# A change to a kernel

A Trainium2 kernel in Tile. Each change is traced through the code before it is run; then its result is given, and at the end why.

## The inputs

From the reference program:

~~~python
D_MODEL = 1024
BATCH = 1
SEQ = 256
DEPTH = 1
DEC_BATCH = 1
DEC_SEQ = 2048
PAST_LEN = 128
D_MIX = D_MODEL
HEAD_DIM = 64
N_Q_HEADS = (D_MIX // 2) // HEAD_DIM
N_KV_HEADS = 2
Q_PER_KV = N_Q_HEADS // N_KV_HEADS
D_ATTN = N_Q_HEADS * HEAD_DIM
D_KV = N_KV_HEADS * HEAD_DIM
D_LRU = D_MIX - D_ATTN
N_LRU_BLOCKS = 8
LRU_BLOCK = D_LRU // N_LRU_BLOCKS
LRU_C = 8.0
CONV_W = 4
CONV_PAD = (2, 1)
D_IN = D_ATTN + 2 * D_KV + 2 * D_LRU
D_FF = 4 * D_MODEL
GRID_W = 64
ROPE_HALF = HEAD_DIM // 2
ROPE_THETA = 10000.0
Q_BLOCK = 128
EPS = 1e-6
kernel_name = "hymba_rglru_axial_gqa_encoder"
_drawn_inputs = setup_inputs
def setup_inputs(seed: int = 0) -> dict:
    key = jax.random.key(seed)
    ks = jax.random.split(key, 20)
    f32 = jnp.float32
    def nrm(k, shape, scale):
        return jax.random.normal(k, shape, f32) * scale
    a0 = jax.random.uniform(ks[12], (DEPTH, 2, D_LRU), f32, minval=0.9, maxval=0.999)
    return {
        "x_prompt": nrm(ks[0], (BATCH, SEQ, D_MODEL), 1.0),
        "x_sample": nrm(ks[1], (DEC_BATCH, DEC_SEQ, D_MODEL), 1.0),
        "norm_mix_g": 1.0 + nrm(ks[2], (DEPTH, D_MODEL), 0.02),
        "w_in": nrm(ks[3], (DEPTH, D_MODEL, D_IN), D_MODEL ** -0.5),
        "q_norm_g": 1.0 + nrm(ks[4], (DEPTH, HEAD_DIM), 0.02),
        "k_norm_g": 1.0 + nrm(ks[5], (DEPTH, HEAD_DIM), 0.02),
        "conv_w": nrm(ks[6], (DEPTH, CONV_W, D_LRU), CONV_W ** -0.5),
        "conv_b": nrm(ks[7], (DEPTH, D_LRU), 0.01),
        "lru_wa": nrm(ks[8], (DEPTH, 2, N_LRU_BLOCKS, LRU_BLOCK, LRU_BLOCK), LRU_BLOCK ** -0.5),
        "lru_ba": nrm(ks[9], (DEPTH, 2, D_LRU), 0.01),
        "lru_wx": nrm(ks[10], (DEPTH, 2, N_LRU_BLOCKS, LRU_BLOCK, LRU_BLOCK), LRU_BLOCK ** -0.5),
        "lru_bx": nrm(ks[11], (DEPTH, 2, D_LRU), 0.01),
        "lru_lambda": jnp.log(a0) - jnp.log1p(-a0),
        "w_out": nrm(ks[13], (DEPTH, D_MIX, D_MODEL), D_MIX ** -0.5),
        "norm_mlp_g": 1.0 + nrm(ks[14], (DEPTH, D_MODEL), 0.02),
        "w_up": nrm(ks[15], (DEPTH, D_MODEL, D_FF), D_MODEL ** -0.5),
        "w_down": nrm(ks[16], (DEPTH, D_FF, D_MODEL), D_FF ** -0.5),
        "norm_final_g": 1.0 + nrm(ks[17], (D_MODEL,), 0.02),
    }
def setup_inputs(seed=0):
    import zlib
    import numpy as np
    out = dict(_drawn_inputs(seed))
    spreads = {}
    factors = {'norm_mix_g': 4.647,
     'q_norm_g': 8.0,
     'k_norm_g': 8.0,
     'lru_ba': 36.691,
     'lru_bx': 33.948,
     'norm_mlp_g': 10.885,
     'norm_final_g': 8.213,
     'conv_b': 6.241}
    for name, (base, spread) in spreads.items():
        noise = np.random.default_rng([zlib.crc32(name.encode()), seed]).standard_normal(out[name].shape)
        drawn = base * np.exp(spread * noise) if base else spread * noise
        out[name] = __import__('jax').numpy.asarray(drawn.astype(out[name].dtype))
    for name, factor in factors.items():
        out[name] = (out[name] * factor).astype(out[name].dtype)
    return out
~~~

## The kernel

This version passes the check below. Parts that the changes do not touch are left out, as marked.

~~~python
import itertools
import math
from contextlib import ExitStack
import numpy as np
import concourse.bass as bass
import concourse.tile as tile
from concourse import mybir
from concourse._compat import with_exitstack
from concourse.masks import make_identity
F32 = mybir.dt.float32
FR = mybir.dt.float32r
AF = mybir.ActivationFunctionType
ALU = mybir.AluOpType
AX = mybir.AxisListType
PSUM = bass.MemoryType.PSUM
P = 128
D = 1024
KC = D // P
SEQ = 256
DEC = 2048
T = SEQ + DEC
NT = 512
EPS = 1e-6
NFF = 32
G = 4
NG = NFF // G
NORM_AT = 9
EVERY = 5
LRU_EVERY = 1
EVAC = 300
ORDER_S = [6, 0, 2, 7, 13, 12, 8, 4, 1, 3, 11, 5, 9, 10]
ORDER_T = [4, 5, 0, 6, 1, 10, 8, 2, 11, 7, 3, 12, 9, 13]
AHEAD = [4, 3, 3]
WBUFS = [3, 3, 3]
POOL_SUB = 3
PA_AT = [1, 1]
PA_END = 12
SWAP16 = [(i + 16) % 32 for i in range(32)]
V_GMIX, V_GMLP, V_GFIN = 0, 8, 16
V_QG, V_QGS, V_KG, V_KGS = 24, 25, 26, 27
V_CW, V_CB = 28, 44
V_BA, V_BX, V_LAM = 48, 56, 64
NV = 72
def f32(ap):
    return ap.bitcast(F32)
class Ticks:
    def __init__(self):
        self.active = []
    def spawn(self, g):
        self.active.append(g)
        return g
    def tick(self):
        for g in list(self.active):
            if next(g, self) is self:
                self.active.remove(g)
    def drain(self):
        while self.active:
            self.tick()
@with_exitstack
def trunk(ctx, tc, xT, w_in, w_out, w_up, w_down, vecs, wa, wx, cos, sin, outT):
    nc = tc.nc
    mm = nc.tensor.matmul
# ... lines 63 to 69 left out
    store = nc.sync.dma_start
    def loadr(out, src):
        load(f32(out), src)
    ticks = Ticks()
    tick, spawn = ticks.tick, ticks.spawn
    const = ctx.enter_context(tc.tile_pool(name="const", bufs=1))
    dram = ctx.enter_context(tc.tile_pool(name="dram", bufs=1, space=bass.MemoryType.DRAM))
    def dtile(shape, name):
        return dram.tile(shape, F32, name=name, tag=name)
    def ctile(shape, name, dt=F32):
        return const.tile(shape, dt, name=name, tag=name)
    vec = ctile([P, NV], "vec")
    load(vec, vecs)
    def vcol(i):
        return vec[:, i:i + 1]
    eps = ctile([P, 1], "eps")
    nc.vector.memset(eps, EPS)
    ident = ctile([P, P], "ident")
    make_identity(nc, ident)
    ones_d = ctile([P, P], "ones_d")
    nc.vector.memset(ones_d, 1.0 / D)
    segs = [("p", 0, SEQ)] + [(f"s{i}", SEQ + NT * i, NT) for i in range(4)]
    k_d = {r: dtile([2, P, n], f"k_d{r}") for r, n in (("p", SEQ), ("s", DEC))}
    v_d = {r: dtile([P, n // P, 2, P], f"v_d{r}") for r, n in (("p", SEQ), ("s", DEC))}
    q_d = {r: dtile([4, 2, P, n], f"q_d{r}") for r, _, n in segs}
    a_d = {r: dtile([4, 2, P, n], f"a_d{r}") for r, _, n in segs}
    r_d = {r: dtile([4, 2, P, n], f"r_d{r}") for r, n in (("p", SEQ), ("s", DEC))}
    gel_d = {r: dtile([4, P, n], f"gel_d{r}") for r, n in (("p", SEQ), ("s", DEC))}
    sp_d = [[dtile([P, DEC], f"sp{i}_d{c}") for i in range(3)] for c in range(4)]
    x2_d = {r: dtile([8, P, n], f"x2_d{r}") for r, _, n in segs}
    class WStream:
        def __init__(self, pool, srcs, saved, ahead, bufs, copy, sub):
            self.pool, self.srcs, self.ahead, self.copy, self.sub = pool, srcs, ahead, copy, sub
            self.saved = saved
            self.bufs = dict(zip(("wf", "wh", "wl"), bufs))
            self.at = [0, 0, 0]
            self.f, self.h, self.l = {}, {}, {}
            self.kept = {}
        def _tile(self, tag, dt, i):
            return self.pool.tile([P, 512], dt, tag=tag, name=f"{tag}_{i}", bufs=self.bufs[tag])
        def load(self, end):
            while self.at[0] < end:
                i = self.at[0]
                hi, _, first = self.saved[i]
                if first or hi is None:
                    self.f[i] = self._tile("wf", F32, i)
                    load(self.f[i], self.srcs[i])
                self.at[0] += 1
        def advance(self, now):
            self.load(min(now + self.ahead[0], len(self.srcs)))
            for st, a in list(enumerate(self.ahead))[1:]:
                while self.at[st] < min(now + a, len(self.srcs)):
                    i = self.at[st]
# ... lines 123 to 127 left out
                    if st == 1:
# ... lines 129 to 133 left out
                        else:
                            loadr(tile_, hi)
                    else:
                        self.l[i] = tile_
# ... lines 138 to 141 left out
                        else:
                            loadr(tile_, lo)
                    self.at[st] += 1
        def __getitem__(self, ik):
            i, k = ik
            s = slice(P * k, P * k + P)
            return self.h[i][:, s], self.l[i][:, s]
    def faster(g, every):
        for i, _ in enumerate(g):
            if i % (every + 1) != every:
                yield
    def evac(dst, src):
        with tc.high_priority(offset=EVAC):
            act(dst, src, AF.Copy)
    def halves(src):
        return [src[:, 0:512], src[:, 512:1024]]
    def mm3(ps, wh, wl, xh, xl, first, last):
        mm(ps, wh, xh, start=first, stop=False)
        mm(ps, wh, xl, start=False, stop=False)
        mm(ps, wl, xh, start=False, stop=last)
    def rsqrt_newton(ps, r, w, mul):
        act(r, ps, AF.Abs_reciprocal_sqrt, bias=eps)
        mul(w, r, r, op=ALU.mult)
        stt(out=w, in0=ps, scalar=EPS, in1=w, op0=ALU.add, op1=ALU.mult)
        stt(out=r, in0=w, scalar=3.0, in1=r, op0=ALU.subtract, op1=ALU.mult)
# ... lines 167 to 170 left out
    for _ in segs:
# ... lines 172 to 175 left out
    for key in keys:
# ... lines 177 to 188 left out
        saved.append((*scratch[key], first))
    nb = (len(srcs) - n1) // len(segs)
    wp = ctx.enter_context(tc.tile_pool(name="w", bufs=1))
    ws = WStream(wp, srcs, saved, AHEAD, WBUFS, lambda i: nc.vector.tensor_copy if i < n1 else nc.scalar.copy,
                 lambda i: gtt if n1 <= i < n1 + nb and i % POOL_SUB else tt)
    ps_m = ctx.enter_context(tc.tile_pool(name="psm", bufs=1, space=PSUM))
    banks = [itertools.cycle(("m0", "m1", "m2"))]
    def mm_tile(name):
        return ps_m.tile([P, NT], F32, tag=next(banks[0]), name=name)
    half = []
    for i in range(2):
        o = ctile([P, P], f"ones_{i}", FR)
        nc.vector.memset(f32(o), 0.0)
        nc.vector.memset(f32(o[:, 64 * i:64 * i + 64]), 1.0)
        half.append(o)
    gfin = ctile([P, 8], "gfin")
    cbuf = ctile([P, 1], "cbuf")
    right = ctx.enter_context(ExitStack())
    def load_keys(r, k1, k2, o, n):
        for k, i in ((k1[0:64], 0), (k1[64:128], 1), (k2[0:64], 0)):
            loadr(k[:, :, o:o + n], k_d[r][i, :, o:o + n].rearrange("(a p) n -> p a n", a=2))
    def load_cat(r, t0, n, up):
        cat = []
        for i in range(4):
            c4 = up.tile([P, G, n], FR, tag=f"u{i % 2}", name=f"cat{i}")
            src = a_d[r][:, i] if i < 2 else r_d["p" if r == "p" else "s"][:, i - 2, :, t0:t0 + n]
            loadr(c4, src.rearrange("c p n -> p c n"))
            cat.append(c4)
        return cat
    with ExitStack() as c1:
        hp = c1.enter_context(tc.tile_pool(name="h1", bufs=2))
        cp = c1.enter_context(tc.tile_pool(name="c1", bufs=1))
        xs_ = right.enter_context(ExitStack())
        xp = xs_.enter_context(tc.tile_pool(name="x1", bufs=KC, side="right"))
        sb = c1.enter_context(tc.tile_pool(name="s1", bufs=1))
        sl = c1.enter_context(tc.tile_pool(name="sl1", bufs=2))
        lr = c1.enter_context(tc.tile_pool(name="lru", bufs=1))
        ps_a = c1.enter_context(tc.tile_pool(name="psa1", bufs=1, space=PSUM))
        ps_g = c1.enter_context(tc.tile_pool(name="psg1", bufs=3, space=PSUM))
        ones_h = cp.tile([P, P], F32, name="ones_h")
        nc.vector.memset(ones_h, 0.0)
        nc.vector.memset(ones_h[0:64, 0:64], 1.0 / 64)
        nc.vector.memset(ones_h[64:128, 64:128], 1.0 / 64)
        def load_x(t0, n, tag):
            xs = []
            for k in range(KC):
                x = xp.tile([P, NT], F32, tag=tag, name="x")
                load(x[:, :n], xT[k * P:(k + 1) * P, t0:t0 + n])
                xs.append(x)
            return xs
        def norm1(xs, n):
            ps = ps_a.tile([P, 2, NT], F32, tag="st", name="ps_n")
            if n == SEQ:
                for k in range(KC):
                    s = xs[k][:, SEQ:2 * SEQ]
                    act(s, xs[k][:, :n], AF.Square)
                    mm(ps[:, 0, :n], ones_d, s, start=k == 0, stop=k == KC - 1)
            else:
                yield from norm_acc(xs, n, ps)
            yield
            r = sb.tile([P, NT], F32, tag="acc", name="r1")
            w = sb.tile([P, NT], F32, tag="sq", name="w1")
# ... lines 251 to 259 left out
        def norm1_split(xs, n, out, r=None):
# ... lines 261 to 263 left out
            hh = hp.tile([P, KC, NT], FR, tag="hh", name="hh")
            hl = hp.tile([P, KC, NT], FR, tag="hl", name="hl")
            out.append((hh, hl))
            for k in range(KC):
                x = xs[k]
                if r is not None:
                    tt(x[:, :n], x[:, :n], r[:, :n], op=ALU.mult)
                act(hh[:, k, :n], x[:, :n], AF.Identity, scale=vcol(V_GMIX + k))
                stt(out=hl[:, k, :n], in0=x[:, :n], scalar=vcol(V_GMIX + k), in1=f32(hh[:, k, :n]),
                    op0=ALU.mult, op1=ALU.subtract)
        def norm_acc(xs, n, ps):
            acc = sb.tile([P, NT], F32, tag="acc", name="acc")
            for k in range(KC):
# ... lines 277 to 279 left out
                else:
                    s = sb.tile([P, NT], F32, tag="sq", name="sq")
                    act(s[:, :n], x[:, :n], AF.Square)
                    gtt(acc[:, :n], acc[:, :n], s[:, :n], op=ALU.add)
                if k % 2:
                    yield
            mm(ps[:, 0, :n], ones_d, acc[:, :n], start=True, stop=True)
        sets = [0, 1]
        xs_p = load_x(0, SEQ, "xa")
        ws.load(AHEAD[0])
        h_p = []
        def enter_p():
            r = yield from norm1(xs_p, SEQ)
            yield from norm1_split(xs_p, SEQ, h_p, r)
        for _ in enter_p():
            pass
        CUT = 1022
# ... lines 297 to 301 left out
        ts(lt[0], lam, -1.0, None, op0=ALU.mult)
        tt(lt[1], lt[0], lam, op=ALU.max)
        act(lt[1], lt[1], AF.Exp, scale=-1.0 / 16)
        for _ in range(4):
            tt(lt[1], lt[1], lt[1], op=ALU.mult)
        ts(lt[2], lt[1], 2.0, None, op0=ALU.add)
        nc.vector.reciprocal(lt[2], lt[2])
        tt(lt[1], lt[1], lt[2], op=ALU.mult)
        tt(lt[2], lt[1], lt[1], op=ALU.mult)
# ... lines 311 to 314 left out
        tt(lt[3], lt[3], lt[1], op=ALU.mult)
        ts(lt[4], lt[0], 0.0, None, op0=ALU.max)
        stt(out=lt[4], in0=lt[3], scalar=2.0, in1=lt[4], op0=ALU.mult, op1=ALU.add)
        ts(hrate, lt[4], -4.0, None, op0=ALU.mult)
# ... lines 319 to 325 left out
        def load_gates(c):
            wgf = sl.tile([P, 512], F32, tag="gz", name="wgf", bufs=2).rearrange("p (g d n) -> p g d n", g=2, d=2)
            nc.vector.memset(wgf, 0.0)
            for g, src in enumerate((wa, wx)):
                for b in range(2):
                    store(wgf[64 * b:64 * b + 64, g, :, 64 * b:64 * b + 64],
                          src[:, 2 * c + b].rearrange("d i o -> i d o"))
            wgh = cp.tile([P, 2, 2, P], FR, tag="wgh", name="wgh", bufs=2)
            act(wgh, wgf, AF.Copy)
            wgl = cp.tile([P, 2, 2, P], FR, tag="wgl", name="wgl", bufs=2)
            tt(wgl, wgf, f32(wgh), op=ALU.subtract)
            return wgh, wgl
        def project(i, h, n):
            ps = mm_tile("ps_in")
            for k in range(KC):
                mm3(ps[:, :n], *ws[2 * i + k // 4, k % 4], h[0][:, k, :n], h[1][:, k, :n], k == 0, k == KC - 1)
                if k == 3:
                    tick()
            tick()
            return ps
        def do_gelu(dst, n, ps):
            y = sl.tile([P, NT], F32, tag="gy", name="gy", bufs=2)
            z = sl.tile([P, NT], F32, tag="gz", name="gz", bufs=2)
# ... lines 349 to 353 left out
            yield
            act(z[:, :n], z[:, :n], AF.Tanh, scale=math.sqrt(2.0 / math.pi))
            yield
            stt(out=z[:, :n], in0=z[:, :n], scalar=1.0, in1=y[:, :n], op0=ALU.add, op1=ALU.mult)
            store(dst, z[:, :n])
        def do_qk(q, g, n, m, pos, outs):
            ps = ps_a.tile([P, 2, NT], F32, tag="st", name="ps_q")
            pf = ps.rearrange("p a n -> p (a n)")[:, :n]
            for o in range(0, n, NT):
                w = min(NT, n - o)
                s = sb.tile([P, NT], F32, tag="b", name="qs", bufs=3)
                act(s[:, :w], q[:, o:o + w], AF.Square)
                mm(pf[:, o:o + w], ones_h, s[:, :w], start=True, stop=True)
            yield
            r = sb.tile([P, 1024], F32, tag="r", name="rq")
            act(r[:, :n], pf, AF.Abs_reciprocal_sqrt, bias=eps)
            for o in range(0, n, NT):
                w = min(NT, n - o)
                sw = sb.tile([P, NT], F32, tag="b", name="qsw", bufs=3)
                qq = q[:, o:o + w]
                nc.vector.stream_shuffle(sw[:, :w], qq, SWAP16)
                p0, pw = pos + (o if m > SEQ else 0), min(m, w)
                ct = sb.tile([P, NT], F32, tag="ct", name="ct")
                sn = sb.tile([P, NT], F32, tag="sn", name="sn")
# ... lines 378 to 384 left out
                t = sb.tile([P, NT], F32, tag="b", name="wq", bufs=3)
# ... lines 386 to 391 left out
                for oo, ww, dh, dl in outs:
                    if oo < o or oo >= o + w:
                        continue
                    qh = sl.tile([P, NT], FR, tag="xh", name="qh", bufs=2)
                    act(qh[:, :ww], q[:, oo:oo + ww], AF.Copy)
                    ql = sl.tile([P, NT], FR, tag="xl", name="ql", bufs=2)
                    tt(ql[:, :ww], q[:, oo:oo + ww], f32(qh[:, :ww]), op=ALU.subtract)
                    store(dh, f32(qh[:, :ww]))
                    store(dl, f32(ql[:, :ww]))
                yield
        def do_v(r, t0, n, ps):
            v = sl.tile([P, NT], F32, tag="gy", name="v", bufs=2)
            evac(v[:, :n], ps[:, :n])
            yield
            pt = ps_g.tile([P, NT], F32, tag="g", name="pt")
# ... lines 407 to 410 left out
            for o in range(0, n // P, 2):
                vt = sl.tile([P, NT], FR, tag="xh", name="vt", bufs=2)
                vv = vt.rearrange("p (i k f) -> p i k f", i=2, k=2)
                for kv in range(2):
                    src = p4[:, o:o + 2, 64 * kv:64 * kv + 64]
                    hi = vv[:, :, kv, 64 - 64 * kv:128 - 64 * kv]
                    act(hi, src, AF.Copy)
                    tt(vv[:, :, kv, 64 * kv:64 * kv + 64], src, f32(hi), op=ALU.subtract)
                store(v_d[r][:, t0 // P + o:t0 // P + o + 2], f32(vv))
                yield
        def lru_gates(gates, xb, xc, gt, o, m, c):
            act(xc[:, o:o + m], xb[:, 0:m], AF.Identity, scale=vcol(V_CW + 4 * c), bias=vcol(V_CB + c))
            for j in range(1, 4):
                stt(out=xc[:, o:o + m], in0=xb[:, j:j + m], scalar=vcol(V_CW + 4 * c + j),
                    in1=xc[:, o:o + m], op0=ALU.mult, op1=ALU.add)
            xh = sl.tile([P, NT], FR, tag="xh", name="xh", bufs=2)
            act(xh[:, :m], xc[:, o:o + m], AF.Copy)
            xl = sl.tile([P, NT], FR, tag="xl", name="xl", bufs=2)
            gtt(xl[:, :m], xc[:, o:o + m], f32(xh[:, :m]), op=ALU.subtract)
            yield
            for d in range(2):
                for g in range(2):
                    ps = ps_g.tile([P, NT], F32, tag="g", name="ps_g")
                    mm3(ps[:, :m], gates[0][:, g, d, :], gates[1][:, g, d, :], xh[:, :m], xl[:, :m], True, True)
                    gi = 8 * g + 4 * d + c
                    act(gt[g][d][:, o:o + m], ps[:, :m], AF.Tanh, scale=0.5, bias=hba[:, gi:gi + 1])
                yield
        gate_w = {}
        LW = 1026
        convs = {}
        def lru(pieces, groups, w, done, gen):
            xc, af, ab, vf, vb = [lr.tile([P, LW], F32, tag=t, name=t) for t in ("xc", "af", "ab", "vf", "vb")]
            s2 = lr.tile([P, 2, LW], F32, tag="s2", name="s2")
# ... lines 444 to 457 left out
            for (a, s, v, d) in ((af, sf, vf, 0), (ab, sb_, vb, 1)):
                for (o, m, c, _) in groups:
                    q = slice(4 * d + c, 4 * d + c + 1)
                    act(s[:, o:o + m], a[:, o:o + m], AF.Tanh, scale=qrate[:, q], bias=qrate[:, q])
                    act(a[:, o:o + m], a[:, o:o + m], AF.Exp, scale=hrate[:, q], bias=hrate[:, q])
                stt(out=v[:, :w], in0=v[:, :w], scalar=1.0, in1=xc[:, :w], op0=ALU.add, op1=ALU.mult)
            yield
            act(s2[:, :, :w], s2[:, :, :w], AF.Sqrt, scale=0.25)
            for (a, s, v) in ((af, sf, vf), (ab, sb_, vb)):
                stt(out=s[:, :w], in0=a[:, :w], scalar=1.0, in1=s[:, :w], op0=ALU.add, op1=ALU.mult)
# ... lines 468 to 473 left out
        def lru_prompt(xb):
            done = []
            yield from lru([(xb[:, c, :], SEQ * c, SEQ, c) for c in range(4)],
                           [(SEQ * c, SEQ, c, None) for c in range(4)], 4 * SEQ, done, 0)
            while len(gelus["p"]) < 4 or any(g in ticks.active for g in gelus["p"]):
                yield
            for c in range(4):
                ge = sb.tile([P, NT], F32, tag="b", name="ge", bufs=3)
                load(ge[:, :SEQ], gel_d["p"][c])
                lru_out(sl, r_d["p"][c], ge[:, :SEQ], *[t[:, SEQ * c:SEQ * c + SEQ] for t in done], 0.0)
                yield
        def lru_sample(c, xb, hf, gen):
            gate_w.pop(c, None)
            mine = cuts[2:] if hf else cuts[:2]
            t0 = mine[0][0]
            n = sum(m for _, m in mine)
            done = []
            yield from lru([(xb[:, o - t0:], o - t0, m, c) for o, m in mine],
                           [(0, n, c, cfw[:, c:c + 1] if hf else None)], n, done, gen)
            if hf == 0:
                nc.vector.tensor_copy(cfw[:, c:c + 1], done[2][:, n - 1:n])
            for d, t in zip(sp_d[c], done):
                store(d[:, t0:t0 + n], t[:, :n])
        def lru_out(pool, dst, ge, ab, ub, hf, init):
            w = ge.shape[1]
            scan(ub[:, ::-1], ab[:, ::-1], ub[:, ::-1], init, op0=ALU.mult, op1=ALU.add)
            gtt(hf, hf, ub, op=ALU.add)
            stt(out=hf, in0=hf, scalar=0.5, in1=ge, op0=ALU.mult, op1=ALU.mult)
            rh = pool.tile([P, NT], FR, tag="xh", name="rh", bufs=2)
            act(rh[:, :w], hf, AF.Copy)
            rl = pool.tile([P, NT], FR, tag="xl", name="rl", bufs=2)
            tt(rl[:, :w], hf, f32(rh[:, :w]), op=ALU.subtract)
            store(dst[0], f32(rh[:, :w]))
            store(dst[1], f32(rl[:, :w]))
        def attention_p(heads):
            def xa(name, dt=FR):
                return xp.tile([P, NT], dt, tag="xa", name=name)
            k1, k2, vv = [xp.tile([P, NT], FR, tag="xb", name=t) for t in ("k1p", "k2p", "vvp")]
            vv = vv.rearrange("p (c a n) -> p c a n", a=2, n=P)
            k1, k2 = [t.rearrange("p (a n) -> p a n", a=2) for t in (k1, k2)]
            load_keys("p", k1, k2, 0, SEQ)
            nc.gpsimd.memset(f32(k2[64:65]), 1.0)
            loadr(vv, v_d["p"])
            yield
            for j in heads:
                o_sb = xp.tile([P, NT], F32, tag="xb", name="osbp")
                accs = []
                for kv in range(2):
                    rows = slice(64 * kv, 64 * kv + 64)
                    other = slice(64 - 64 * kv, 128 - 64 * kv)
                    qd, ql = xa("qdp"), xa("qlp")[0:65]
                    for t, i in ((qd[0:64], 0), (qd[64:128], 0), (ql[0:64], 1)):
                        loadr(t.rearrange("p (j n) -> p j n", j=2), q_d["p"][j:j + 2, i, rows, :].rearrange("j p n -> p j n"))
                    yield
                    mx = sb.tile([P, 4], F32, tag="mxp", name="mxp", bufs=2)
                    for i in range(0, 4, 2):
                        s = ps_m.tile([P, NT], F32, tag="m2", name="s_mxp")
                        for e in range(2):
                            mm(s[:, e * SEQ:(e + 1) * SEQ], qd[:, (i + e) * P:(i + e + 1) * P], k1[:, kv, :],
                               start=True, stop=True)
                        nc.vector.tensor_reduce(mx[:, i:i + 2], s.rearrange("p (e n) -> p e n", e=2), axis=AX.X, op=ALU.max)
                    yield
                    pm = ps_m.tile([P, NT], F32, tag="m2", name="pmp")
                    for i in range(4):
                        nc.tensor.transpose(pm[0:1, i * P:(i + 1) * P], mx[:, i:i + 1], ident)
                    act(ql[64:65, :], pm[0:1, :], AF.Copy, scale=-1.0)
                    yield
                    pfs, parts = [], []
                    for c in range(2):
                        ks = slice(c * P, (c + 1) * P)
                        s = ps_m.tile([P, NT], F32, tag="m2", name="s_tp")
                        mm(s, k1[:, kv, ks], qd, start=True, stop=False)
                        mm(s, k2[0:65, kv, ks], ql, start=False, stop=True)
                        pf = xa("pfp", F32)
                        act(pf, s, AF.Exp)
                        ph = xa("php")
                        act(ph, pf, AF.Copy)
                        pl = xa("plp")
                        tt(pl, pf, f32(ph), op=ALU.subtract)
# ... lines 553 to 556 left out
                    po = ps_m.tile([P, NT], F32, tag="m2", name="pop")
                    for i, (c, t) in enumerate(parts):
                        mm(po, vv[:, c, kv, :], t, start=i == 0, stop=i == 3)
                    sh = xa("shp", F32)
                    act(sh[rows, :], po[other, :], AF.Copy)
                    tt(o_sb[rows, :], po[rows, :], sh[rows, :], op=ALU.add)
                    ah, al = [xp.tile([P, NT], FR, tag="xb", name=t) for t in ("ahp", "alp")]
                    act(ah, pfs[1], AF.Copy)
                    tt(al, pfs[1], f32(ah), op=ALU.subtract)
                    accs += [(half[kv], ah), (half[kv], al)]
                    yield
                pden = ps_m.tile([P, NT], F32, tag="m2", name="pdenp")
                for i, (hv, t) in enumerate(accs):
                    mm(pden, hv, t, start=i == 0, stop=i == 3)
                rc = xa("rcp", F32)
                nc.vector.reciprocal(rc, pden)
                gtt(o_sb, o_sb, rc, op=ALU.mult)
                yield
                oh, ol = xa("ohp"), xa("olp")
                act(oh, o_sb, AF.Copy)
                tt(ol, o_sb, f32(oh), op=ALU.subtract)
                for i, t in enumerate((oh, ol)):
                    store(a_d["p"][j:j + 2, i].rearrange("j p n -> p j n"), f32(t).rearrange("p (j n) -> p j n", j=2))
        XW = 4 * (SEQ + 3)
# ... lines 581 to 585 left out
        def lru_worker():
            while queue or not closed:
                if queue:
                    yield from queue.pop(0)
                yield
# ... lines 591 to 594 left out
        def norms(items):
            for xs in items:
                yield from norm1(xs, NT)
            for xs in items:
                yield from norm1_split(xs, NT, h_s)
        spawn(norms([xs0, xs1]))
        xb = lr.tile([P, XW], F32, tag="xb", name="xb_p", bufs=2)
        xb4 = xb.rearrange("p (c n) -> p c n", c=4)
        nc.vector.memset(xb4[:, :, 0:2], 0.0)
        nc.vector.memset(xb4[:, :, SEQ + 2:SEQ + 3], 0.0)
        qs = sb.tile([P, 1024], F32, tag="a", name="q_p", bufs=2)
        for i, m in enumerate(order_p):
# ... lines 607 to 620 left out
            elif m == 4:
                ks = sb.tile([P, 1024], F32, tag="a", name="k_p", bufs=2)
                evac(ks[:, :SEQ], ps[:, :SEQ])
                spawn(do_qk(ks, qkg[:, 2:4], SEQ, SEQ, 0, [(0, SEQ, k_d["p"][0], k_d["p"][1])]))
            else:
                spawn(do_v("p", 0, SEQ, ps))
        sets.append(0)
        for hf in range(2):
            for ii, m in enumerate((order_s, order_t)[hf]):
# ... lines 630 to 640 left out
                if hf and ii == PA_END:
# ... lines 642 to 645 left out
                    u_p2 = right.enter_context(tc.tile_pool(name="up2", bufs=2, side="right"))
                    h_p2 = right.enter_context(tc.tile_pool(name="hp2", bufs=1, side="right"))
                    cat = load_cat("p", 0, SEQ, u_p2)
                if 6 <= m < 10:
# ... lines 650 to 653 left out
                    xb = lr.tile([P, XW], F32, tag="xb", name="xb", bufs=2)
                    if hf == 0:
                        nc.vector.memset(xb[:, 0:2], 0.0)
                        off = 2
                    else:
                        nc.vector.tensor_copy(xb[:, 0:4], tail[:, c, :])
                        nc.vector.memset(xb[:, 1028:1029], 0.0)
                        off = 4
                if m <= 4:
                    qs = sb.tile([P, 1024], F32, tag="a", name="qk", bufs=2)
                for t in range(2):
                    t0 = 1024 * hf + NT * t
                    while len(h_s) <= 2 * hf + t:
                        tick()
                    ps = project(i, h_s[2 * hf + t], NT)
                    if ii == len(order_s) - 1:
                        sets.append(t)
                    if 6 <= m < 10:
                        evac(xb[:, off + NT * t:off + NT * t + NT], ps)
                    elif m >= 10:
                        spawn(do_gelu(gel_d["s"][m - 10, :, t0:t0 + NT], NT, ps))
                    elif m == 5:
                        spawn(do_v("s", t0, NT, ps))
                    else:
                        evac(qs[:, NT * t:NT * t + NT], ps)
                if 6 <= m < 10:
                    if hf == 0:
                        nc.vector.tensor_copy(tail[:, c, :], xb[:, 2 + 1020:2 + 1024])
                    convs[gen] = 3 if hf else 2
                    queue.append(lru_sample(c, xb, hf, gen))
                elif m <= 4:
                    outs = []
                    for t in range(2):
                        if m == 4:
                            t0 = 1024 * hf + NT * t
                            outs.append((NT * t, NT, k_d["s"][0, :, t0:t0 + NT], k_d["s"][1, :, t0:t0 + NT]))
                        else:
                            outs.append((NT * t, NT, q_d[f"s{2 * hf + t}"][m, 0], q_d[f"s{2 * hf + t}"][m, 1]))
                    g = qkg[:, 2:4] if m == 4 else qkg[:, 0:2]
                    spawn(do_qk(qs, g, 1024, 1024, 1024 * hf, outs))
        closed.append(True)
        ticks.drain()
    with ExitStack() as c2:
        banks[0] = itertools.cycle(("m0", "m1"))
        sm = c2.enter_context(tc.tile_pool(name="m2", bufs=1))
        kvp = c2.enter_context(tc.tile_pool(name="kv", bufs=1))
        qp = c2.enter_context(tc.tile_pool(name="q2", bufs=2))
        pp = c2.enter_context(tc.tile_pool(name="p2", bufs=3))
        sb = c2.enter_context(tc.tile_pool(name="s2", bufs=2))
        ps_s = c2.enter_context(tc.tile_pool(name="pss", bufs=2, space=PSUM))
        ps_x = c2.enter_context(tc.tile_pool(name="psx", bufs=1, space=PSUM))
        kv_s = [kvp.tile([P, 2, DEC], FR, tag="k1", name="k1"), kvp.tile([65, 2, DEC], FR, tag="k2", name="k2"),
                kvp.tile([P, DEC // P, 320], FR, tag="vv", name="vv2")]
        nc.gpsimd.memset(f32(kv_s[1][64:65]), 1.0)
        nc.gpsimd.memset(f32(kv_s[2][:, :, 128:192]), 1.0)
        def load_kv():
            for o in range(0, DEC, NT):
                load_keys("s", *kv_s[:2], o, NT)
                yield
            for o in range(0, DEC // P, 4):
                for kv in range(2):
                    loadr(kv_s[2][:, o:o + 4, 192 * kv:192 * kv + P], v_d["s"][:, o:o + 4, kv])
                yield
        units = []
        for r, _, _ in segs[1:]:
            for j in range(4):
                for kv in range(2):
                    rows = slice(64 * kv, 64 * kv + 64)
                    units.append((kv_s, DEC, kv, [q_d[r][j, i, rows, :] for i in range(2)],
                                  [a_d[r][j, i] for i in range(2)], 1))
        def qview(ap, nj):
            return ap.rearrange("p (j n) -> p j n", j=nj) if nj > 1 else ap
        def load_q(u):
            _, _, _, q, _, nj = units[u]
            qd = qp.tile([P, NT], FR, tag="qd", name="qd", bufs=3)
            loadr(qview(qd[0:64], nj), q[0])
            loadr(qview(qd[64:128], nj), q[0])
            return qd
        def load_ql(u):
            _, _, _, q, _, nj = units[u]
            ql = qp.tile([65, NT], FR, tag="ql", name="ql2")
            loadr(qview(ql[0:64], nj), q[1])
            return ql
        qt = {}
        def guard(u):
            (k1, _, _), nk, kv, _, _, _ = units[u]
            if u + 1 < len(units):
                qt[u + 1] = load_q(u + 1)
            qd = qt[u]
            ql = load_ql(u)
            qt[u] = (qd, ql)
            w = min(nk, NT)
            nb = nk // w
            mx = sb.tile([P, 4, 4], F32, tag="mx", name="mx", bufs=2)
            for b in range(nb):
                for i in range(4):
                    s = ps_x.tile([P, NT], F32, tag="aux", name="s_mx", bufs=2)
                    mm(s[:, :w], qd[:, i * P:(i + 1) * P], k1[:, kv, b * w:(b + 1) * w], start=True, stop=True)
                    nc.vector.tensor_reduce(mx[:, i, b:b + 1], s[:, :w], axis=AX.X, op=ALU.max)
                    yield
            m4 = mx[:, :, 0]
            if nb > 1:
                m4 = sb.tile([P, 4], F32, tag="m4", name="m4", bufs=2)
                nc.vector.tensor_reduce(m4, mx[:, :, :nb], axis=AX.X, op=ALU.max)
            yield
            pm = ps_x.tile([P, NT], F32, tag="aux", name="pm", bufs=2)
            for i in range(4):
                nc.tensor.transpose(pm[0:1, i * P:(i + 1) * P], m4[:, i:i + 1], ident)
            act(ql[64:65, :], pm[0:1, :], AF.Copy, scale=-1.0)
        def finish(u, accs, o_sb, sd):
            _, _, _, _, out, nj = units[u]
            pden = ps_x.tile([P, NT], F32, tag="aux", name="pden", bufs=2)
            for i, (hv, a) in enumerate(accs):
                mm(pden, hv, a, start=i == 0, stop=i == 3)
            rc = sb.tile([P, NT], F32, tag="sh", name="rc", bufs=1)
            tt(rc, pden, sd, op=ALU.add)
            yield
            for i in range(4):
                nc.vector.reciprocal(rc[:, i * P:(i + 1) * P], rc[:, i * P:(i + 1) * P])
                yield
            gtt(o_sb, o_sb, rc, op=ALU.mult)
            yield
            oh = sb.tile([P, NT], FR, tag="dh", name="oh", bufs=2)
            act(oh, o_sb, AF.Copy)
            ol = sb.tile([P, NT], FR, tag="dl", name="ol", bufs=2)
            tt(ol, o_sb, f32(oh), op=ALU.subtract)
            store(out[0], qview(f32(oh), nj))
            store(out[1], qview(f32(ol), nj))
            finished.append(u)
        finished = []
        finals = []
        pair = []
        def combine(u, po, pq, acc):
            kv = units[u][2]
            rows = slice(64 * kv, 64 * kv + 64)
            other = slice(64 - 64 * kv, 128 - 64 * kv)
            if kv == 0:
                pair[:] = [sb.tile([P, NT], F32, tag="osb", name="osb", bufs=1),
                           sb.tile([P, NT], F32, tag="sd", name="sd", bufs=1), []]
            o_sb, sd, accs = pair
            sh = sb.tile([P, NT], F32, tag="sh", name="sh", bufs=1)
            act(sh[rows, :], po[other, :], AF.Copy)
            act(sd[rows, :], pq[other, :], AF.Copy)
            tt(o_sb[rows, :], po[rows, :], sh[rows, :], op=ALU.add)
            tt(o_sb[rows, :], pq[rows, :], o_sb[rows, :], op=ALU.add)
            yield
            ah = sb.tile([P, NT], FR, tag="dh", name="dh", bufs=2)
            act(ah, acc, AF.Copy)
            al = sb.tile([P, NT], FR, tag="dl", name="dl", bufs=2)
            tt(al, acc, f32(ah), op=ALU.subtract)
# ... lines 804 to 807 left out
        LAG = 3
        def attention():
# ... lines 810 to 813 left out
            for u, (kvt, nk, kv, _, _, _) in enumerate(units):
                nkc = nk // P
                k1, k2, vv = kvt
                qd, ql = qt.pop(u)
                g = guard(u + 1) if u + 1 < len(units) else iter(())
                acc = sb.tile([P, NT], F32, tag="acc2", name="acc2", bufs=2)
                po = ps_x.tile([P, NT], F32, tag="o", name="po")
                pq = ps_m.tile([P, NT], F32, tag="m2", name="pq")
                tail.append(values(u, po, pq, acc, vv, kv, nkc, qd, ql, k1, k2))
                i = 0
                while i < nkc or g is not None:
# ... lines 825 to 836 left out
        def values(u, po, pq, acc, vv, kv, nkc, qd, ql, k1, k2):
            p = {}
            whole, part = 192 * kv, 64 + 64 * kv
            for c in range(nkc + LAG):
                if c < nkc:
                    ks = slice(c * P, (c + 1) * P)
                    s = ps_s.tile([P, NT], F32, tag="s", name="s_t")
                    mm(s, k1[:, kv, ks], qd, start=True, stop=False)
                    mm(s, k2[:, kv, ks], ql, start=False, stop=True)
                if c >= LAG:
                    i = c - LAG
                    ph, pl = p.pop(i)
                    mm(po, vv[:, i, whole:whole + P], ph, start=i == 0, stop=i == nkc - 1)
                    mm(pq, vv[:, i, part:part + P], pl, start=i == 0, stop=i == nkc - 1)
                if c < nkc:
                    act(s, s, AF.Exp)
                    ph = pp.tile([P, NT], FR, tag="ph", name="ph", bufs=LAG + 1)
                    act(ph, s, AF.Copy)
                    pl = pp.tile([P, NT], FR, tag="pl", name="pl", bufs=LAG)
                    tt(pl, s, f32(ph), op=ALU.subtract)
# ... lines 857 to 863 left out
        def mean_sq(acc, n):
            ps = ps_x.tile([P, NT], F32, tag="aux", name="ps_st", bufs=2)
            mm(ps[:, :n], ones_d, acc[:, :n], start=True, stop=True)
            return ps
        def sum_sq(acc, m, src, n):
            if m == 0:
                act(acc[:, :n], src, AF.Square)
            else:
                s = sm.tile([P, NT], F32, tag="ev", name="sq", bufs=2)
                act(s[:, :n], src, AF.Square)
                gtt(acc[:, :n], acc[:, :n], s[:, :n], op=ALU.add)
        at = itertools.count(n1)
        def out_evac(r, m, t0, n, ps, hh, hl, acc):
            x = sm.tile([P, NT], F32, tag="xr", name="xr", bufs=2)
            load(x[:, :n], xT[m * P:(m + 1) * P, t0:t0 + n])
            tt(x[:, :n], x[:, :n], ps[:, :n], op=ALU.add)
            act(hh[:, m, :n], x[:, :n], AF.Identity, scale=vcol(V_GMLP + m))
            stt(out=hl[:, m, :n], in0=x[:, :n], scalar=vcol(V_GMLP + m), in1=f32(hh[:, m, :n]),
                op0=ALU.mult, op1=ALU.subtract)
            store(x2_d[r][m], x[:, :n])
            sum_sq(acc, m, x[:, :n], n)
            if m == KC - 1:
# ... lines 886 to 890 left out
                for o in range(0, n, P):
                    nc.vector.reciprocal(r2[:, o:o + P], r2[:, o:o + P])
                    yield
        def up_evac(ps, n, uh, ul, f):
            e = sm.tile([P, NT], F32, tag="ev", name="rl2", bufs=2)
            act(e[:, :n], ps[:, :n], AF.Relu)
            act(uh[:, f, :n], e[:, :n], AF.Square)
            gtt(e[:, :n], e[:, :n], e[:, :n], op=ALU.mult)
            yield
            tt(ul[:, f, :n], e[:, :n], f32(uh[:, f, :n]), op=ALU.subtract)
        def final(r, t0, n, ys, r2):
            acc = sm.tile([P, NT], F32, tag="accf", name="accf", bufs=1)
            for m in range(KC):
                y = ys[m]
                x = sm.tile([P, NT], F32, tag="xr", name="x2r", bufs=2)
# ... lines 906 to 913 left out
            rr = sm.tile([P, NT], F32, tag="accf", name="r3", bufs=1)
            w = sm.tile([P, NT], F32, tag="ev", name="w3", bufs=2)
# ... lines 916 to 923 left out
        def last_prepare(r, n, y, m, r2):
            x = sm.tile([P, NT], F32, tag="xr", name="x2r", bufs=2)
            load(x[:, :n], x2_d[r][m])
            gtt(y[:, :n], y[:, :n], r2[:, :n], op=ALU.mult)
            yield
            gtt(y[:, :n], y[:, :n], x[:, :n], op=ALU.add)
        def last_add(y, s, m, ps, r2, sq):
            z = sm.tile([P, NT], F32, tag="ev", name="zl", bufs=2)[:, s]
# ... lines 932 to 943 left out
        def last_end(t0, s, ys, sums):
            yield
            ps = ps_x.tile([P, NT], F32, tag="aux", name="ps_f", bufs=2)[:, s]
            for i, t in enumerate(sums):
                mm(ps, ones_d, t, start=i == 0, stop=i == 2)
            yield
            rr = sm.tile([P, NT], F32, tag="xr", name="rl", bufs=2)[:, s]
            w = sm.tile([P, NT], F32, tag="xr", name="wl", bufs=2)[:, s]
# ... lines 952 to 958 left out
        def mlp(r, t0, n, hp, up, yp, cat, last=False):
            hh = hp.tile([P, KC, n], FR, tag="hh", name="h2h")
            hl = hp.tile([P, KC, n], FR, tag="hl", name="h2l")
            acc = sm.tile([P, NT], F32, tag="r2", name="accm", bufs=1)
# ... lines 963 to 974 left out
            ys = [yp.tile([P, n], F32, tag="y", name=f"y{m}") for m in range(KC)]
            us = {}
            for kind, g, f in up_down():
                if kind == "u":
                    if f == 0:
                        us[g] = (up.tile([P, G, n], FR, tag="u0", name="uh"), up.tile([P, G, n], FR, tag="u1", name="ul"))
# ... lines 981 to 989 left out
                elif not (last and g == NG - 1):
                    uh, ul = us[g]
                    for e in range(2):
# ... lines 993 to 999 left out
                        if g == 0:
                            act(y[:, :n], ps[:, :n], AF.Copy)
                        else:
                            tt(y[:, :n], y[:, :n], ps[:, :n], op=ALU.add)
                            if last and g == NG - 2:
                                spawn(last_prepare(r, n, y, 2 * f + e, acc))
            if last:
                uh, ul = us[NG - 1]
                for o in range(0, n, n // 2):
                    s = slice(o, o + n // 2)
                    sq = sm.tile([P, NT], F32, tag="accf", name="sql", bufs=1)
                    sums = []
# ... lines 1012 to 1022 left out
        def lru_back(ob):
            for c in range(4):
                init = 0.0
                for t0, m in reversed(cuts):
                    s = slice(t0, t0 + m)
                    ts_ = [ob.tile([P, NT], F32, tag=t, name=t, bufs=2)[:, :m] for t in ("ab", "ub", "hf", "ge")]
                    for d, t in zip(sp_d[c] + [gel_d["s"][c]], ts_):
# ... lines 1030 to 1035 left out
        for m in range(KC):
            ws.kept[len(srcs) - KC + m] = [t.rearrange("p a n -> p (a n)")[:, NT * m:NT * m + NT] for t in kv_s[::2]]
        spawn(load_kv())
        spawn(faster(attention(), EVERY))
        with ExitStack() as c3:
            back = spawn(lru_back(c3.enter_context(tc.tile_pool(name="back", bufs=2))))
            mlp(*segs[0], h_p2, u_p2, c3.enter_context(tc.tile_pool(name="yp2", bufs=8)), cat)
# ... lines 1043 to 1045 left out
        hp = c2.enter_context(tc.tile_pool(name="h2", bufs=1))
        yp = c2.enter_context(tc.tile_pool(name="y2", bufs=8))
        up = c2.enter_context(tc.tile_pool(name="u2", bufs=2))
        for b, (r, t0, n) in list(enumerate(segs))[1:]:
            while 8 * b - 1 not in finished:
                tick()
# ... lines 1052 to 1066 left out
def _constants():
    pos = np.arange(DEC)
    inv = (np.float32(10000.0) ** (-np.arange(0, 32, 2, dtype=np.float32) / np.float32(32))).astype(np.float32)
    rows = (pos // 64).astype(np.float32)
    cols = (pos % 64).astype(np.float32)
    cos = np.zeros((P, DEC), np.float32)
    sin = np.zeros((P, DEC), np.float32)
    for p in range(P):
        d = p % 64
        ang = (rows if d < 32 else cols) * inv[d % 16]
        cos[p] = np.cos(ang)
        sin[p] = np.sin(ang) * (-1.0 if d % 32 < 16 else 1.0)
    return cos, sin
def _layout(i):
# ... lines 1081 to 1092 left out
    qg = np.tile(a["q_norm_g"][0], 2)
    kg = np.tile(a["k_norm_g"][0], 2)
# ... lines 1095 to 1105 left out
_INS = ["xT", "w_in", "w_out", "w_up", "w_down", "vecs", "wa", "wx", "cos", "sin"]
def kernel(**inputs):
# ... lines 1108 to 1112 left out
    for name in _INS:
        arrays[f"in_{name}_dram"] = lay[name]
        args.append(nc.dram_tensor(f"in_{name}_dram", lay[name].shape, mybir.dt.from_np(lay[name].dtype),
                                   kind="ExternalInput").ap())
    args.append(nc.dram_tensor("out_0_dram", (D, T), F32, kind="ExternalOutput").ap())
    with tile.TileContext(nc, schedule_with_timeline_sim=True) as tc:
        trunk(tc, *args)
    r = _run(nc, [arrays], core_ids=[0])
# ... lines 1121 to 1123 left out
~~~

## The check

Each version is built for the chip and then run in the instruction-level simulator with its race detector on. The run must end, and the outputs must be finite and agree with the reference within bounds. A version can fail by a data race, a semaphore race, a deadlock, NaN or inf, wrong values, a read of memory that it has not written, or a refusal by the build. The simulator fills memory that was never written with NaN and refuses most reads of bytes that still belong to an earlier tile. Tile gives a tile its slot at its first write; tiles of one tag take their slots in the order in which the code first writes them, while other ready work may be reordered; a deadlock over slots is found when the kernel is built. The race detector takes semaphore waits and drains, with what follows from them, as order. Queue order serves between TensorE's matmuls and transposes, except in the row-tile case below; on another engine it does not order a compute instruction's write after an earlier compute instruction's read, whatever the distance. It also counts as data races, when nothing orders them, two engines on one PSUM bank and 32-partition quadrant, reads included; two matmuls from different row tiles of one tiling mode into one bank and quadrant; and two Pool instructions in which different Q7 cores both read or both write the same 16 partitions, the cores being counted from each operand's start partition. A wait on an engine's compute instruction covers its earlier compute instructions. Most reads of SBUF or PSUM bytes last written under another tensor's name are refused, padding included.

## Change 1, to the kernel above

~~~diff
--- before.py
+++ after.py
@@ -702,14 +702,20 @@
         sb = c2.enter_context(tc.tile_pool(name="s2", bufs=2))
         ps_s = c2.enter_context(tc.tile_pool(name="pss", bufs=2, space=PSUM))
         ps_x = c2.enter_context(tc.tile_pool(name="psx", bufs=1, space=PSUM))
-        kv_s = [kvp.tile([P, 2, DEC], FR, tag="k1", name="k1"), kvp.tile([65, 2, DEC], FR, tag="k2", name="k2"),
+        kv_s = [kvp.tile([P, 2, DEC], FR, tag="k1", name="k1"), kvp.tile([P, 2, DEC], FR, tag="k2", name="k2"),
                 kvp.tile([P, DEC // P, 320], FR, tag="vv", name="vv2")]
-        nc.gpsimd.memset(f32(kv_s[1][64:65]), 1.0)
+        nc.gpsimd.memset(f32(kv_s[1][0:64]), 0.0)
+        nc.gpsimd.memset(f32(kv_s[1][0:1]), 1.0)
+        q2s = [qp.tile([P, NT], FR, tag=f"q2{i}", name="q2", bufs=1) for i in range(2)]
+        for t in q2s:
+            nc.gpsimd.memset(f32(t[0:64]), 0.0)
         nc.gpsimd.memset(f32(kv_s[2][:, :, 128:192]), 1.0)
         def load_kv():
             for o in range(0, DEC, NT):
-                load_keys("s", *kv_s[:2], o, NT)
-                yield
+                for t, i in ((kv_s[0][0:64], 0), (kv_s[0][64:128], 0), (kv_s[1][64:128], 1)):
+                    loadr(t[:, :, o:o + NT], k_d["s"][i, :, o:o + NT].rearrange("(a p) n -> p a n", a=2))
+                if o % (2 * NT):
+                    yield
             for o in range(0, DEC // P, 4):
                 for kv in range(2):
                     loadr(kv_s[2][:, o:o + 4, 192 * kv:192 * kv + P], v_d["s"][:, o:o + 4, kv])
@@ -727,12 +733,12 @@
             _, _, _, q, _, nj = units[u]
             qd = qp.tile([P, NT], FR, tag="qd", name="qd", bufs=3)
             loadr(qview(qd[0:64], nj), q[0])
-            loadr(qview(qd[64:128], nj), q[0])
+            loadr(qview(qd[64:128], nj), q[1])
             return qd
         def load_ql(u):
             _, _, _, q, _, nj = units[u]
-            ql = qp.tile([65, NT], FR, tag="ql", name="ql2")
-            loadr(qview(ql[0:64], nj), q[1])
+            ql = q2s[u % 2]
+            loadr(qview(ql[64:128], nj), q[0])
             return ql
         qt = {}
         def guard(u):
@@ -745,11 +751,16 @@
             w = min(nk, NT)
             nb = nk // w
             mx = sb.tile([P, 4, 4], F32, tag="mx", name="mx", bufs=2)
-            for b in range(nb):
+            for b in range(0, nb, 2):
                 for i in range(4):
-                    s = ps_x.tile([P, NT], F32, tag="aux", name="s_mx", bufs=2)
-                    mm(s[:, :w], qd[:, i * P:(i + 1) * P], k1[:, kv, b * w:(b + 1) * w], start=True, stop=True)
-                    nc.vector.tensor_reduce(mx[:, i, b:b + 1], s[:, :w], axis=AX.X, op=ALU.max)
+                    ss = [ps_x.tile([P, NT], F32, tag="aux", name="s_mx", bufs=2) for _ in range(2)]
+                    for e, t in enumerate((qd, ql)):
+                        rows = slice(64 * e, 64 * e + 64)
+                        mm(ss[e], t[rows, i * P:(i + 1) * P], k1[rows, kv, (b + e) * w:(b + e + 1) * w],
+                           start=True, stop=True)
+                    for e in range(2):
+                        nc.vector.tensor_reduce(mx[:, i, b + e:b + e + 1], ss[e], axis=AX.X, op=ALU.max)
+                    yield
                     yield
             m4 = mx[:, :, 0]
             if nb > 1:
@@ -759,7 +770,7 @@
             pm = ps_x.tile([P, NT], F32, tag="aux", name="pm", bufs=2)
             for i in range(4):
                 nc.tensor.transpose(pm[0:1, i * P:(i + 1) * P], m4[:, i:i + 1], ident)
-            act(ql[64:65, :], pm[0:1, :], AF.Copy, scale=-1.0)
+            act(ql[0:1, :], pm[0:1, :], AF.Copy, scale=-1.0)
         def finish(u, accs, o_sb, sd):
             _, _, _, _, out, nj = units[u]
             pden = ps_x.tile([P, NT], F32, tag="aux", name="pden", bufs=2)
~~~

### Trace

1. The hunks.
- Hunk 1: `k2` grows from [65,2,DEC] to [128,2,DEC]. Two Pool memsets write `k2[0:64]`=0, then `k2[0:1]`=1. New tiles `q2s[0..1]` (tags q20, q21, bufs=1, [128,512] FR) get rows 0:64 zeroed on Pool. `load_kv` loads k hi into both halves of `k1` and k lo into `k2[64:128]`, and yields only when `o % 1024` is non-zero.
- Hunk 2: `qd[64:128]` takes `q[1]` (lo). `ql` becomes `q2s[u % 2]` with `q[0]` in rows 64:128. Tag "ql" goes away.
- Hunk 3: `guard` takes key blocks in pairs, with two "aux" PSUM tiles and two K=64 matmuls from rows 0:64 and 64:128; two yields per trip.
- Hunk 4: the negated max goes to `ql[0:1]`.

2. Arithmetic in `values`. Before: k1=[kh;kl], qd=[qh;qh], k2=[kh;1], ql=[ql;-max], sum kh·qh + kl·qh + kh·ql − max. After: `mm(s, k1[:, kv, ks], qd)` has k1=[kh;kh], qd=[qh;ql], giving kh·qh + kh·ql. `mm(s, k2[:, kv, ks], ql)` has k2=[1,0×63;kl] and ql=[−max,0×63;qh], giving −max + kl·qh. The three products match, and both operands now span 128 partitions, so the contraction sizes agree.

3. Are all rows of the second matmul written before the read? `k2` rows 0:64 come from the memset over the whole [2,DEC] extent, rows 64:128 from the loads at o=0,512,1024,1536. `q2s` rows 1:64 are zeroed once and no printed line writes them again; row 0 comes from `act(ql[0:1, :], ...)`, rows 64:128 from `loadr`. No NaN fill meets a zero row of `k2`.

4. The guard's maximum. DEC=2048, w=512, nb=4, b=0 and 2. For e=0: `qd[0:64]`=qh against `k1[0:64]`=kh, block b. For e=1: `ql[64:128]`=qh against `k1[64:128]`=kh, block b+1. `mx[:, i, b+e]` fills columns 0,1 then 2,3 for i=0..3, all that `mx[:, :, :nb]` reads. The maximum is now of kh·qh, without kl·qh, a low-half term. The shift cancels between numerator and denominator, and the small offset cannot overflow `Exp`. `ql = load_ql(u)` stands above the loop, so its DMA is traced before the first read.

5. Row tiles. `lhsT` and `rhs` start at the same partition, 0 for e=0 and 64 for e=1. The Trainium skill, "TensorE: Matmul & The Clock Gate", requires the tile position to match the operands' start partitions at 0/32/64/96, which holds. Do two row tiles write one bank unordered? Within a trip `ss[0]` and `ss[1]` hold different banks if both slots are free. Across trips a slot may pass from an e=0 tile to an e=1 tile. The new write then waits for the release of the old tile, which follows its `tensor_reduce`, which waited on the old matmul's semaphore. That chain is semaphore order. Each matmul has `start=True, stop=True` in a bank of its own, so no written-bits are shared.

6. Slots of "aux" (bufs=2). Both `ss` tiles are written and reduced before the first `yield`, so nothing else is traced while the pair is open. Could another user hold a slot across a yield? `pden` in `finish` is read by `tt(rc, pden, sd)` before its yield, and `pm` is read at once. `last_end` holds `ps_f` over a `yield`, and the readers of `mean_sq`'s tile are left out. Suppose one slot is held that way: `ss[0]` takes the free slot, is reduced and released, and `ss[1]` reuses it, since the reduce of `ss[0]` does not depend on `ss[1]`. Later readers of the held tile need nothing from the guard. No cycle appears in the printed lines.

7. Pool neighbours. The queue holds memset `k2[0:64]`, memset `k2[0:1]`, memsets `q2s[0][0:64]` and `q2s[1][0:64]`, then memset of `vv` columns 128:192. The first two overlap on partition 0, a write after write on one tile that Tile tracks. Both start at partition 0, so core 0 writes partition 0 in both. The Trainium skill, "GPSIMD Engine Reference", places the hazard between different cores, and here the same core serves those bytes. The `q2s` and `vv` memsets also start at partition 0, with the same mapping. The removed memset started at partition 64 and carried the order of that row before the matmul; the new memsets carry the same dependency.

8. Trace order of the key loads against `guard(0)`. Tile builds dependencies from traced order, so a read traced before its load would see unwritten bytes. `load_kv` is spawned before `attention`, so it steps first in each tick. Tick 1: o=0 gives 0%1024=0, no yield; o=512 yields, so blocks 0 and 1 are traced. Tick 2: o=1024 no yield, o=1536 yields, so blocks 2 and 3 are traced. The guard's first trip needs blocks 0 and 1, present at tick 1. b=2 comes after 8 yields of the guard; `faster` with EVERY=5 passes at most two inner steps per tick, so b=2 falls well after tick 2. The value loads begin at tick 3, two ticks earlier than before. The head of `attention` is left out.

9. Pacing. The old guard yielded 16 times in the loop plus once; the new one yields 2×4×2=16 times plus once. The interleave in the left-out part of `attention` therefore sees the same count.

10. Reuse of `q2s[u % 2]`. These are persistent tiles, so a rewrite traced before an older read would silently feed the wrong query. `guard(u + 1)` writes `q2s[(u+1) % 2]`, last read by unit u−1. In `values` the reads of `ql` are under `if c < nkc`; the LAG trips c=16..18 read only `ph`, `pl`, `vv`. The printed `while i < nkc or g is not None` runs at least nkc=16 steps per unit before the next unit's `g` is created. Units 0,1,2 use q20,q21,q20, and unit 31 uses q21. The loop body is left out; on the printed lines the reads of unit u−1 precede the load for u+1, and Tile orders that write after them by semaphore.

11. `ws.kept` uses `kv_s[::2]`, that is `k1` and `vv`, whose shapes are unchanged.

12. Space. `k2` stays 2×2048×4=16384 bytes per partition, since the partition count does not change the reservation. Tag "ql" held 2×2048 bytes in `qp` (bufs=2); q20 and q21 hold 2048 each. PSUM: m0-m2 3 banks, "s" 2, "aux" 2, "o" 1, total 8 as before.

13. Legality. The memsets write SBUF through `f32` views from partition 0. `act` writes one partition of an FR tile at partition 0 from PSUM partition 0. The DMAs copy float32 to float32 views with matching [64,2,512] and [64,512] shapes. Whether the builder has a restriction on a float32r matmul with K=64 at row 64, the Trainium skill does not say.

14. Weighing. The scores are the same three products, every row read is written, and space is unchanged. The riskiest new access is the pair of row-tile matmuls, closed by `ss = [ps_x.tile(... tag="aux", bufs=2) for _ in range(2)]` with a reduce between reuses of a bank. Next is the reuse of `q2s`, closed by `if c < nkc` around the reads of `ql`. The remaining risks are a build refusal of the row-64 float32r matmul and the unseen loop body. The forecast is a pass.

Verdict before the run: it passes the check (chance of passing: 77 in 100).

### Result

The version passed the check. It also gave the right result on a Trainium2 chip.

## Why change 1 passed

A near version read memory that it had not written, or went out of bounds:

~~~text
RuntimeError: Attempt to read data for sbuf tensor k1_5225 (id: 786) accessed memory that's potentially conflicting with
  - hh_3353 (line 264, id: 528)
~~~

From that version to this one:

~~~diff
--- before.py
+++ after.py
@@ -715,5 +715,6 @@
                 for t, i in ((kv_s[0][0:64], 0), (kv_s[0][64:128], 0), (kv_s[1][64:128], 1)):
                     loadr(t[:, :, o:o + NT], k_d["s"][i, :, o:o + NT].rearrange("(a p) n -> p a n", a=2))
-                yield
+                if o % (2 * NT):
+                    yield
             for o in range(0, DEC // P, 4):
                 for kv in range(2):
~~~

The most fragile place is the trace order of the key loads against `guard(0)`. The change makes the guard read two key blocks in its first trip: `k1[rows, kv, (b + e) * w:(b + e + 1) * w]` with b=0 covers columns 0:512 (e=0, rows 0:64) and 512:1024 (e=1, rows 64:128) before any `yield`. The deciding rule: dependencies come from tile access history in traced order, so a read traced before its load waits on nothing and meets the slot's old bytes. The tick order comes from the code: `spawn(load_kv())` precedes `spawn(faster(attention(), EVERY))`.

`if o % (2 * NT): yield` keeps it right. At o=0 there is no yield and at o=512 there is one, so tick 1 traces blocks 0 and 1; tick 2 traces o=1024 and 1536.

The near version yields after every block, so tick 1 loads only o=0. Its message shows a read of `k1_5225` on bytes still belonging to `hh_3353`, an earlier tile in that space. The message names no instruction; the reader is likely the e=1 matmul on columns 512:1024. The original kernel also yields per block, but its guard read one block per 4 yields, which the loader outran. The chip result of the near version: not run.

The trace in hindsight. Step 8 decided it: ticks 1 and 2 load blocks 0-1 and 2-3, ahead of the guard's b=0 and of b=2 after 8 yields. Step 14 ranked the row-tile pair and the `q2s` reuse as riskiest and omitted the load order, where the near version broke. Steps 6, 8, 9 and 10 rested partly on left-out lines (readers of `mean_sq`, head and loop body of `attention`). The simulator pass settles the build's acceptance of the K=64 float32r matmul at row 64, the "aux" slots and the `q2s` reuse; the chip run separately gave right values.

To carry over. When a change makes an interleaved generator read more blocks before its first `yield`, count tick by tick that the loading generator has traced every one of those blocks first.
